# A change to a kernel

A Trainium2 kernel in raw Bass. Each change is traced through the code before it is run; then its result is given, and at the end why.

## The inputs

From the reference program:

~~~python
D_MODEL = 1024
BATCH = 1
SEQ = 512
DEPTH = 2
GRID_W = 64
CTX_LEN = 256
FOUR_GROUPS = 4
FOUR_GC = D_MODEL // 8
FOUR_WIDTH = FOUR_GROUPS * FOUR_GC
NA_HEADS = 8
NA_HEAD_DIM = D_MODEL // 16
NA_WIDTH = NA_HEADS * NA_HEAD_DIM
NA_WIN_ROWS = 8
NA_WIN_COLS = 16
POOL_SIZES = (2, 4, 8, 16)
POOL_GC = D_MODEL // len(POOL_SIZES)
MLP_HIDDEN = 4 * D_MODEL
N_MOD = 6
RMS_EPS = 1e-6
N_EVEN = (DEPTH + 1) // 2
N_ODD = DEPTH // 2
DEPTH_2 = 1
ATTN_HEAD_DIM = 64
ATTN_Q_HEADS = 16
ATTN_KV_HEADS = 2
ATTN_GROUP = ATTN_Q_HEADS // ATTN_KV_HEADS
ATTN_WIDTH = ATTN_Q_HEADS * ATTN_HEAD_DIM
ATTN_KV_WIDTH = ATTN_KV_HEADS * ATTN_HEAD_DIM
WINDOW = 128
ATTN_BLOCK = 128
HGRN_EXPAND = 128
HGRN_HEADS = D_MODEL // HGRN_EXPAND
HGRN_K = HGRN_EXPAND
HGRN_V = D_MODEL // HGRN_HEADS
HGRN_KEY_WIDTH = HGRN_HEADS * HGRN_K
HGRN_WIDTH = HGRN_HEADS * HGRN_V
CHUNK = 64
FFN_HIDDEN = -(-(8 * D_MODEL) // (3 * 256)) * 256
EPS = 1e-6
NEG_INF = -1e30
IN_WIDTH = sum(IN_SPLITS)
def setup_inputs(seed=0):
    out = dict(first_inputs(seed))
    for name, value in second_inputs(seed + 1).items():
        if name != "x":
            out[name + "_2"] = value
    return out
def setup_inputs(seed=0):
    import zlib
    import numpy as np
    out = dict(_drawn_inputs(seed))
    spreads = {}
    factors = {'norm1_g': 5.946,
     'q_norm_g': 8.0,
     'k_norm_g': 8.0,
     'rpb': 8.0,
     'norm_mix_g_2': 4.952,
     'b_in_2': 8.0,
     'attn_sinks_2': 58.927,
     'hgrn_lb_logits_2': 8.0,
     'hgrn_norm_g_2': 8.0,
     'norm_ffn_g_2': 3.247}
    for name, (base, spread) in spreads.items():
        noise = np.random.default_rng([zlib.crc32(name.encode()), seed]).standard_normal(out[name].shape)
        drawn = base * np.exp(spread * noise) if base else spread * noise
        out[name] = __import__('jax').numpy.asarray(drawn.astype(out[name].dtype))
    for name, factor in factors.items():
        out[name] = (out[name] * factor).astype(out[name].dtype)
    return out
~~~

## The kernel

This version passes the check below. Parts that the changes do not touch are left out, as marked.

~~~python
from contextlib import ExitStack
import numpy as np
import concourse.bass as bass
from concourse import mybir
F32 = mybir.dt.float32
F32R = mybir.dt.float32r
ALU = mybir.AluOpType
ACT = mybir.ActivationFunctionType
AX_X = mybir.AxisListType.X
P = 128
D = 1024
KC = D // P
S = 512
# ... lines 14 to 18 left out
KB = 1024
NH, DH = 8, 64
# ... lines 21 to 27 left out
PLAN = [("v", 2), ("k", 2), ("q", 2), ("f", 2), ("wout", 4), ("mlp0", 32), ("pool", 4), ("mlp1", 32),
        ("aq", 4), ("akv", 1), ("ga", 8), ("hgrn", 16), ("gb", 8), ("wout2", 4), ("ffn", 34)]
FIRST, _at = {}, 0
for _name, _n in PLAN:
    FIRST[_name] = _at
# ... lines 33 to 50 left out
def build_program(nc, t):
    es = ExitStack()
    with es:
# ... lines 54 to 56 left out
        def at(name, shape, dt, offset):
            return nc.alloc_sbuf_tensor_at(name, shape, dt, offset=base + offset)
# ... lines 59 to 67 left out
        A = o
# ... lines 69 to 105 left out
        ff = at("ff", [P, 2, 2, S // 2], F32, RAW0 + 24 * KB)
        sc = at("sc", [P, 3, 2, S], F32, A + 68 * KB)
        pT = at("pT", [P, 2, 2, S], F32, A + 80 * KB)
        sq = at("sq", [P, 2, S], F32, A + 80 * KB)
        tt = at("tt", [P, 2, S], F32, A + 84 * KB)
        ysb = at("ysb", [P, 2, 4, P], F32, RAW0 + 12 * KB)
        cw = at("cw", [P, FG, 2 * P], F32, RAW0 + 8 * KB)
        sqs0 = at("sqs0", [P, S], F32, A + 88 * KB)
        sqs1 = at("sqs1", [P, S], F32, A + 72 * KB)
        mask = at("mask", [P, 3, 256], F32, RAW0 + 28 * KB)
        csilb = at("csilb", [P, D], F32, A + 88 * KB)
        rrow = at("rrow", [P, 2, P], F32, A + 74 * KB)
        xrow = at("xrow", [P, 2, P], F32, A + 73 * KB)
        ah = at("ah", [P, KC, S], F32R, A)
        al = at("al", [P, KC, S], F32R, A + 16 * KB)
        mh = at("mh", [P, KC, S], F32R, A + 32 * KB)
        ml = at("ml", [P, KC, S], F32R, A + 48 * KB)
        rsb = at("rsb", [P, S], F32, A + 78 * KB)
        ccol = at("ccol", [P, 2], F32, A + 77 * KB)
        srow = at("srow", [P, BC], F32, A + 75 * KB)
        r1 = at("r1", [P, 2, S], F32, A + 64 * KB)
        v1 = at("v1", [P, 2, S], F32, A + 68 * KB)
        prow = at("prow", [P, FG, BC], F32, A + 88 * KB)
        band = at("band", [P, 3, FG, 144], F32, A)
        zt = at("zt", [P, FG, 4, BC], F32, A + 16 * KB)
        aqT = at("aqT", [P, KC, S], F32, A + 32 * KB)
        akT = at("akT", [P, S], F32, A + 48 * KB)
        av = at("av", [P, 4, P], F32, A + 50 * KB)
        wmask = at("wmask", [P, 2, 256], F32, A + 52 * KB)
# ... lines 135 to 141 stand in the diff
        yh = at("yh", [P, KC, S], F32, A + 32 * KB)
        hq = at("hq", [P, 2, S], F32, A)
        hk = at("hk", [P, 2, S], F32, A + 4 * KB)
        hv = at("hv", [P, 2, 4, 2 * P], F32, A + 8 * KB)
        hg = at("hg", [P, 2, S], F32, A + 86 * KB)
        ex = at("ex", [P, 4, S], F32, A + 16 * KB)
        lf = at("lf", [P, S], F32, A + 24 * KB)
        cum = at("cum", [P, S], F32, A + 26 * KB)
        krt = at("krt", [P, 4, P], F32, A + 28 * KB)
        qb = at("qb", [P, S], F32, A + 30 * KB)
        att = at("att", [P, S], F32, A + 48 * KB)
        st = at("st", [P, 8, P], F32, A + 50 * KB)
        rmask = at("rmask", [P, S], F32, A + 54 * KB)
        cmask = at("cmask", [P, S], mybir.dt.uint32, A + 56 * KB)
        bhrow = at("bhrow", [P, HG_HEADS, P], F32, A + 58 * KB)
        osq = at("osq", [P, S], F32, A + 62 * KB)
        ort = at("ort", [P, S], F32, A + 80 * KB)
        sgm = at("sgm", [P, S], F32, A + 82 * KB)
        onum = at("onum", [P, S], F32, A + 84 * KB)
        gq0 = at("gq0", [P, 2, S], F32, A + 58 * KB)
        gq2 = at("gq2", [P, 2, S], F32, A + 48 * KB)
        gq3 = at("gq3", [P, 2, S], F32, A + 54 * KB)
        gs = at("gs", [P, 2, S], F32, A + 32 * KB)
        gz = at("gz", [P, 2, S], F32, A + 36 * KB)
        fin = at("fin", [P, KC, S], F32, A + 40 * KB)
        bank = [nc.alloc_psum_tensor(f"bank{i}", [P, S], F32) for i in range(8)]
        raw_full = [sem(f"raw_full{i}") for i in range(RAW)]
        split_hi, split_lo = sem("split_hi"), sem("split_lo")
        bank_full = [sem(f"bank_full{i}") for i in range(4)]
# ... lines 171 to 196 left out
        pt_full, pt_copied, o_full, o_hi, o_lo = sem("pt_full"), sem("pt_copied"), sem("o_full"), sem("o_hi"), sem("o_lo")
        square_ready, a_hi, a_lo = sem("square_ready"), sem("a_hi"), sem("a_lo")
        prow_full, prow_ready = sem("prow_full"), sem("prow_ready")
        band_in, yp_full, yp_free = sem("band_in"), sem("yp_full"), sem("yp_free")
        b2_in, lb_ready = sem("b2_in"), sem("lb_ready")
        s2_full, smax2, sink_in, p2_exp, p2_recip, p2_norm = (
            sem("s2_full"), sem("smax2"), sem("sink_in"), sem("p2_exp"), sem("p2_recip"), sem("p2_norm"))
        pt2_full, pt2_copied, o2_full, o2_hi, o2_lo = sem("pt2_full"), sem("pt2_copied"), sem("o2_full"), sem("o2_hi"), sem("o2_lo")
        merged_ready, ga_open = sem("merged_ready"), sem("ga_open")
        GB_GATE = (gq0, sg, gq2, gq3)
        hg_in, att_zero = sem("hg_in"), sem("att_zero")
        q_sig, f_sig, k_done, f_lin, f_log = sem("q_sig"), sem("f_sig"), sem("k_done"), sem("f_lin"), sem("f_log")
        cum_ready, diff_ready, ex_done, qd_done, kd_done, qb_done, kr_done = (
            sem("cum_ready"), sem("diff_ready"), sem("ex_done"), sem("qd_done"), sem("kd_done"), sem("qb_done"), sem("kr_done"))
        krt_full, krt_copied, att_full, att_done, upd_full, st_done, oh_full = (
            sem("krt_full"), sem("krt_copied"), sem("att_full"), sem("att_done"), sem("upd_full"), sem("st_done"), sem("oh_full"))
        osq_ready, osum_full, oroot_ready, orstd_ready, on_ready, on_gated, yh_ready = (
            sem("osq_ready"), sem("osum_full"), sem("oroot_ready"), sem("orstd_ready"), sem("on_ready"), sem("on_gated"), sem("yh_ready"))
        y_hi, y_lo, m_hi, m_lo = sem("y_hi"), sem("y_lo"), sem("m_hi"), sem("m_lo")
        gs_ready, gz_ready, zv_ready, z_hi, z_lo, out_ready = (
            sem("gs_ready"), sem("gz_ready"), sem("zv_ready"), sem("z_hi"), sem("z_lo"), sem("out_ready"))
        out_done = sem("out_done")
        S_BANKS = (4, 5, 0)
        def s_bank(i, e):
            return bank[S_BANKS[(2 * i + e) % 3]]
        def table_of(i):
            return 3 * (i // 4) + (0, 1, 1, 2)[i % 4]
        def table_last(t):
# ... lines 225 to 232 stand in the diff
        ones_h = con[:, C_ONH:C_ONH + P]
        ones_v = con[:, C_ONV:C_ONV + P]
        sel = con[:, C_SEL:C_SEL + 2]
        one_col = con[:, C_ONE:C_ONE + 1]
        eps_col = con[:, C_EPS:C_EPS + 1]
        epsq_col = con[:, C_EPSQ:C_EPSQ + 1]
        def f32(x):
            return x.bitcast(F32)
        def mod(layer, j, k):
            return modc[:, 48 * layer + 8 * j + k:48 * layer + 8 * j + k + 1]
        def place(b, per=0):
            if chunks_of(b, per) == 2:
                return b % 2, 2 * ((b - FIRST["pool"]) // 2)
            return b % 2, 0
        def bank_of(b, half):
            return 2 * (b % 2) + half
        def used(b, q=0, per=0):
            return b // 2 + (per // 2) * q if per else b // 2
        def count(b, q=0, per=0):
            return b + per * q if per else b
        def lows(b, quarter=4, q=0, per=0):
            return 4 * b + quarter + 4 * per * q if per else 4 * b + quarter
        def chunks_of(b, per=0):
            return 2 if not per and FIRST["pool"] <= b < FIRST["pool"] + 4 else KC
        def wait_block(eng, b, q=0, per=0):
            eng.wait_ge(bank_full[bank_of(b, 1)], used(b, q, per) + 1)
        HN = [("k", 0), ("k", 1), ("kc", 0), ("k", 2), ("k", 3), ("q", 0), ("q", 1), ("q", 2), ("q", 3), ("kc", 1)]
        HN_AFTER = {(3, -1): 0, (3, 0): 1, (3, 1): 2, (4, 0): 3, (4, 1): 4, (5, 0): 5, (5, 1): 6, (6, 0): 7, (6, 1): 8, (7, 0): 9}
# ... lines 261 to 332 left out
        def _(sp):
# ... lines 334 to 424 left out
            for j in range(5):
                load(b0 + j, t["w_att2"][j])
                if j == 3:
                    wait_block(sp, b0)
                    sp.dma_start(wmask[:], t["wmask"]).then_inc(b2_in, 16)
                    sp.dma_start(bvrow[:], t["bvrow"]).then_inc(b2_in, 16)
            for j in range(8):
                load(FIRST["ga"] + j, t["w_ga"][j] if j < 4 else t["w_ba"][j - 4])
# ... lines 433 to 455 left out
        def _(act):
            def split(b, q=0, per=0, part=None):
                s = b % RAW
                nk = chunks_of(b, per)
                if part == 1:
                    act.activation(wh[:, b % 2, nk // 2:nk], raw[:, s, nk // 2:nk], ACT.Copy).then_inc(split_hi, 4)
                    return
                act.wait_ge(raw_full[s], 16 * (b // RAW + 1) + 16 * (per // RAW) * q if per else 16 * (b // RAW + 1))
                slot, c = place(b, per)
                if (per or b >= 2) and not c:
                    act.wait_ge(bank_full[bank_of(b, 1)], used(b, q, per))
                if 2 <= b < 4:
                    act.wait_ge(ctx_full, b - 1)
                if part == 0:
                    act.activation(wh[:, b % 2, 0:nk // 2], raw[:, s, 0:nk // 2], ACT.Copy)
                    return
                act.activation(wh[:, slot, c:c + nk], raw[:, s, 0:nk], ACT.Copy).then_inc(split_hi, 4)
            def squares(name, src, ks, n=S):
                i = NORM[name]
                for k in ks:
# ... lines 476 to 481 left out
            def plain_highs(name, ks):
                for k in ks:
# ... lines 484 to 487 left out
            def statistics(name, ks):
                for k in ks:
# ... lines 490 to 497 left out
            def highs(name, shift, hi, n=S):
                for k in range(KC):
                    if name in EARLY and k in (4, 5):
                        split(THIRD[name], part=k - 4)
                    act.wait_ge(t_ready, 8 * FULL[name] + k + 1)
                    if shift is None:
                        ins = act.activation(hi[:, k, :], tt[:, k % 2, 0:n], ACT.Copy)
# ... lines 505 to 515 left out
            def rows_out(u):
                act.wait_ge(rows_full, u + 1)
                act.activation(modrow[:, u % 2, :], bank[4 + u % 2][:, 0:2 * P], ACT.Copy).then_inc(rows_copied, 1)
            def squares_ctx(ks):
                for k in ks:
# ... lines 521 to 523 left out
            split(0)
            for k in range(KC):
                if k < KC - 1:
                    rows_out(k + 1)
                if k == 7:
                    split(1)
# ... lines 530 to 540 left out
            def hn_root(i):
# ... lines 542 to 544 left out
                if HN[i][0] == "q":
                    act.activation(tt[:, i % 2], bank[6][:], ACT.Sqrt, bias=epsq_col, scale=float(DH)).then_inc(hroot_ready, 1)
                else:
                    act.activation(tt[:, i % 2], bank[6][:], ACT.Sqrt, bias=eps_col).then_inc(hroot_ready, 1)
            for b in range(8):
                if b:
                    split(b + 1)
                if b in (1, 2):
                    act.wait_ge(ctx_full, b)
                    act.activation(vc[:, :, BC * (b - 1):BC * b], bank[3 + b][:].rearrange("p (a n) -> p a n", a=2), ACT.Copy).then_inc(ctx_free, 1)
# ... lines 555 to 557 left out
                for half in range(2):
# ... lines 559 to 565 left out
                    if b < 2:
                        act.wait_ge(bank_full[bi], used(b) + 1)
                        act.activation(vnat[:, 2 * half:2 * half + 2, BC * b:BC * b + BC],
                                       bank[bi][:].rearrange("p (a n) -> p a n", a=2), ACT.Copy).then_inc(bank_free[bi], 1)
                    if b >= 6:
# ... lines 571 to 573 left out
                        act.activation(fT[:, 2 * (b - 6) + half, :], bank[bi][:], ACT.Copy).then_inc(bank_free[bi], 1)
            def y_copy(g):
# ... lines 576 to 578 left out
                act.activation(ysb[:, g % 2], bank[1][:].rearrange("p (a n) -> p a n", a=4), ACT.Copy).then_inc(y_ready, 1)
            def sine_copy(g):
# ... lines 581 to 583 left out
                act.activation(sine[:], bank[1][:, DFT_SIN:S], ACT.Copy).then_inc(sine_ready, 1)
            def four_high(g):
                act.wait_ge(four_ready, g + 1)
                act.activation(uh[:, g, :], four[:], ACT.Copy).then_inc(four_hi, 1)
# ... lines 588 to 593 left out
            def copy_pt(i):
                if i >= 2:
                    act.wait_ge(o_full, i - 1)
                for e in range(2):
                    act.wait_ge(pt_full, 2 * i + e + 1)
                    act.activation(pT[:, i % 2, e, :], bank[6 + e][:], ACT.Copy).then_inc(pt_copied, 1)
            def o_high(hp):
                act.wait_ge(o_full, 4 * hp + 4)
                act.activation(uh[:, 4 + hp, :].rearrange("p (r w c) -> p w r c", r=ROWS, c=QC),
                               bank[2 + hp % 2][:].rearrange("p (w r c) -> p w r c", r=ROWS, c=QC), ACT.Copy).then_inc(o_hi, 1)
# ... lines 604 to 618 left out
            for b in range(8, 12):
                split(b + 1)
# ... lines 621 to 623 left out
            split(FIRST["mlp0"] + 1)
            statistics("mlp0", (7,))
            root("mlp0")
            def mlp(layer, after):
                b0 = FIRST[f"mlp{layer}"]
                def group(q, last=False, first=False):
                    for j in range(8):
                        for half in range(2 if j < 4 else 0):
                            bi, m = bank_of(b0 + j, half), 2 * j + half
                            if first and j == 0:
# ... lines 634 to 641 left out
                        if (not last or j < 7) and not (first and j == 0):
                            split(b0 + j + 2, q, 8)
                        if last and j >= 4:
                            if j < 7:
                                statistics(after, (2 * (j - 4), 2 * (j - 4) + 1))
                            else:
                                statistics(after, (6,))
                                split(b0 + 33)
                                statistics(after, (7,))
                group(0, first=True)
# ... lines 652 to 657 left out
            def shift_row(i):
                act.wait_ge(prow_full, i + 1)
                act.activation(prow[:, 2 * i:2 * i + 2, :], bank[4 + i][:].rearrange("p (a n) -> p a n", a=2), ACT.Copy).then_inc(prow_ready, 1)
            split(b0 + 2)
# ... lines 662 to 664 left out
            split(b0 + 3)
# ... lines 666 to 669 left out
            split(FIRST["mlp1"])
            for k in range(KC):
                if k == 2:
                    split(FIRST["mlp1"] + 1)
                pool_squares(k)
            root("mlp1")
            highs("mlp1", lambda k: mod(1, 3, k), uh)
            mlp(1, "mix2")
            root("mix2")
            highs("mix2", None, uh)
            act.wait_ge(lb_ready, 1)
            act.activation(lbs[:, 0, :], lbs[:, 0, :], ACT.Sigmoid).then_inc(lb_ready, 1)
            b0 = FIRST["aq"]
            for j in range(5):
                for half in range(2 if j < 4 else 1):
                    bi = bank_of(b0 + j, half)
                    out, col = (aqT[:, 2 * j + half, :], V_BQ + 2 * j + half) if j < 4 else (akT[:], V_BK)
                    if j == 0:
                        act.wait_ge(bank_free[bi], used(b0) + 1)
                        act.activation(out, tt[:, half], ACT.Identity, bias=vec[:, col:col + 1]).then_inc(first_done, 1)
                        continue
                    act.wait_ge(bank_full[bi], used(b0 + j) + 1)
                    act.activation(out, bank[bi][:], ACT.Identity, bias=vec[:, col:col + 1]).then_inc(bank_free[bi], 1)
                if j:
                    split(b0 + j + 2)
            def exp2(i):
                w = keys2(i % 4)
                act.wait_ge(sink_in, 3 * (i // 4) + min(i % 4, 2) + 1)
                if i >= 2:
                    act.wait_ge(pt2_full, i - 1)
                for e in range(2):
                    act.wait_ge(smax2, 2 * i + e + 1)
                    act.activation(pn2[:, i % 2, e, 0:w + 1], sc2[:, i % 2, e, 0:w + 1], ACT.Exp, scale=-1.0, bias=stat[:, 3 + 10 * (i % 2), e:e + 1],
# ... lines 703 to 724 stand in the diff
                for half in range(2):
                    m = 2 * j + half
                    act.wait_ge(bank_free[bank_of(FIRST["ga"] + 3, 1)], used(FIRST["ga"] + 3) + 1)
                    act.activation(merged[:, m, :], merged[:, m, :], ACT.Sigmoid).then_inc(ga_open, 1)
                if j < 3:
                    split(FIRST["ga"] + 6 + j)
            def gate_b(g):
                b = FIRST["gb"] + g
                for half in range(2):
                    bi, m = bank_of(b, half), 2 * g + half
                    act.wait_ge(bank_full[bi], used(b) + 1)
                    act.activation(GB_GATE[g][:, half], bank[bi][:], ACT.Sigmoid, bias=vec[:, V_BGB + m:V_BGB + m + 1]).then_inc(bank_free[bi], 1)
            def head_exps(n):
                act.wait_ge(diff_ready, 2 * n + 1)
                act.activation(ex[:, 1], ex[:, 0], ACT.Exp, scale=-1.0).then_inc(ex_done, 1)
                act.activation(ex[:, 0], ex[:, 0], ACT.Exp).then_inc(ex_done, 1)
                if n:
                    act.wait_ge(st_done, 7 * n)
                    act.wait_ge(qb_done, n)
                act.activation(ex[:, 2], cum[:], ACT.Exp).then_inc(ex_done, 1)
                act.wait_ge(diff_ready, 2 * n + 2)
                act.activation(ex[:, 3], ex[:, 3], ACT.Exp).then_inc(ex_done, 1)
            def head_gate(n):
                b, half = g_block(n), n % 2
                act.wait_ge(bank_full[bank_of(b, half)], used(b) + 1)
                if n >= 2:
                    act.wait_ge(yh_ready, n - 1)
                act.activation(hg[:, n % 2], bank[bank_of(b, half)][:], ACT.Sigmoid, bias=vec[:, V_BHG + n:V_BHG + n + 1]).then_inc(bank_free[bank_of(b, half)], 1)
# ... lines 753 to 758 left out
            def head_turned(n):
# ... lines 760 to 762 left out
                act.activation(krt[:].rearrange("p a n -> p (a n)"), bank[4][:], ACT.Copy).then_inc(krt_copied, 1)
# ... lines 764 to 787 left out
            for half in range(2):
                act.wait_ge(bank_free[bank_of(FIRST["ga"] + 7, half)], used(FIRST["ga"] + 7) + 1)
            for p in periods(1):
                if is_head(p - 2):
                    head_root(p - 2)
                split(qf_block(p) + 1)
# ... lines 794 to 804 left out
                split(qf_block(p) + 2)
# ... lines 806 to 813 left out
            for k in range(KC):
                if k == 3:
                    split(FIRST["gb"] + 3)
                act.wait_ge(yh_ready, k + 1)
                act.activation(ah[:, k, :], yh[:, k, :], ACT.Copy).then_inc(y_hi, 1)
            gate_b(1)
            for g in (2, 3):
                gate_b(g)
                split(FIRST["gb"] + 2 + g)
            for k in range(KC):
                if k % 2 == 0 and k < 6:
                    split(FIRST["gb"] + 6 + k // 2)
                act.wait_ge(merged_ready, k + 1)
                act.activation(uh[:, k, :], merged[:, k, :], ACT.Copy).then_inc(m_hi, 1)
            for j in range(4):
                split(FIRST["wout2"] + j + 1)
# ... lines 830 to 832 left out
            split(FIRST["ffn"] + 1)
# ... lines 834 to 845 left out
            for j in range(24):
                if j % 12 < 8 and j % 2 == 0:
                    gate_units(j, j - 4 * (j // 12))
                if j:
                    split(b0 + j + 2)
            for j in range(10):
                if j < 6 and j % 2 == 0:
                    gate_units(24 + j, 16 + j)
                if j < 8:
                    split(b0 + 24 + j + 2)
# ... lines 856 to 861 left out
        def _(pool):
            def split(b, q=0, per=0):
                pool.wait_ge(split_hi, lows(b, 4, q, per))
                nk = chunks_of(b, per)
                slot, c = place(b, per)
                for k in range(0, nk, 2):
                    pool.tensor_tensor(wl[:, slot, c + k:c + k + 2], raw[:, b % RAW, k:k + 2], f32(wh[:, slot, c + k:c + k + 2]), ALU.subtract).then_inc(split_lo, 8 // nk)
            def add_squares(name, ks, n=S):
                i, sqs = NORM[name], norm_sqs(name)
                for k in ks:
# ... lines 872 to 881 left out
            split(0)
            split(1)
# ... lines 884 to 907 left out
            for b in range(2, 8):
                split(b)
# ... lines 910 to 921 left out
            split(8)
# ... lines 923 to 929 left out
            for b in range(8, 12):
                split(b + 1)
# ... lines 932 to 934 left out
            def mlp(layer, after):
                def group(q, last=False):
                    for j in range(8):
                        split(FIRST[f"mlp{layer}"] + j + 1, q, 8)
# ... lines 939 to 945 left out
            for b in range(FIRST["pool"], FIRST["pool"] + 4):
                split(b + 1)
            mlp(1, "mix2")
            for b in range(FIRST["aq"], FIRST["hgrn"]):
                split(b + 1)
            with pool.Fori(0, 4) as q:
                for j in range(4):
                    split(FIRST["hgrn"] + j + 1, q, 4)
            for b in range(FIRST["gb"], FIRST["ffn"]):
                split(b + 1)
# ... lines 956 to 959 left out
            with pool.Fori(0, 2) as q:
                for j in range(12):
                    split(FIRST["ffn"] + j + 1, q, 12)
            for j in range(10):
                if j < 9:
                    split(FIRST["ffn"] + 24 + j + 1)
# ... lines 966 to 969 left out
        def _(pe):
            def passes(out, ah_, al_, bh, bl, first, last):
                pe.matmul(out, ah_, bh, start=first, stop=False)
# ... lines 973 to 994 left out
            def product_by_token(b, first=0, nk=KC, ready=None):
                c = place(b)[1]
                for half in range(2):
# ... lines 998 to 1000 left out
                    for a in range(2):
                        tok = slice(P * (2 * half + a), P * (2 * half + a) + P)
                        for k in range(nk):
                            if half == 0 and a == 0:
                                if ready:
                                    ready(first + k)
                                if k % 2 == 0:
                                    pe.wait_ge(split_lo, lows(b, k // 2 + 1 if nk == KC else 4))
                            last = passes(bank[bi][:, BC * a:BC * a + BC], uh[:, first + k, tok], ul[:, first + k, tok], wh[:, b % 2, c + k, :], wl[:, b % 2, c + k, :], k == 0, k == nk - 1)
# ... lines 1010 to 1013 left out
            def rows(out, src, first, last):
                for a in range(S // P):
                    ins = pe.matmul(out[32 * a:32 * a + 32, 0:P], ones_v[:, 0:32], src[:, P * a:P * a + P], start=first, stop=last, skip_group_check=True)
# ... lines 1017 to 1175 left out
            def fourier_y(g):
# ... lines 1177 to 1181 left out
                for part in range(2):
                    for a in range(2):
                        o = 2 * P * part + P * a
                        last = pe.matmul(bank[1][:, o:o + P], ff[:, g % 2, part, P * a:P * a + P], cw[:, g, P * part:P * part + P], start=True, stop=True)
                        if part and not a:
                            pe.matmul(bank[1][0:1, o:o + P], fT[:, g, 256:257], cw[:, g, 0:P], start=True, stop=True)
                last.then_inc(y_full, 1)
            def fourier_out(g, part):
                y, cosine = ysb[:, g % 2], bank[1][:, 0:DFT_SIN]
                if part == 0:
# ... lines 1192 to 1199 left out
            def fourier_step(i):
# ... lines 1201 to 1204 left out
                for part in range(2):
                    if i - 1 - part in Y_STEP:
                        fourier_out(Y_STEP[i - 1 - part], part)
# ... lines 1208 to 1278 left out
            def mlp(layer):
                b0, i = FIRST[f"mlp{layer}"], NORM[f"mlp{layer}"]
                def group(q, first=False):
                    for j in range(8):
                        if first and j == 0:
                            first_product(f"mlp{layer}", b0)
                        elif j < 4:
                            product(b0 + j, uh, ul, q, 8, ready=normed(f"mlp{layer}") if j == (1 if first else 0) else None)
# ... lines 1287 to 1303 left out
            def pool_product(g):
                product_by_token(b0 + g, first=2 * g, nk=2, ready=lambda k: pe.wait_ge(xlo_ready, 8 * PLAIN["pool"] + k + 1))
# ... lines 1306 to 1334 left out
            for m in range(2, KC):
                pool_band(m)
                if m == 5:
                    shift_columns(1)
            mlp(1)
            b0 = FIRST["aq"]
            first_product("mix2", b0)
            for j in range(1, 4):
                product(b0 + j, uh, ul, ready=normed("mix2") if j == 1 else None)
            def half_and_half(b, first_by_token, q=0, per=0):
                pe.wait_ge(split_lo, lows(b, 4, q, per))
                for half in range(2):
                    bi = bank_of(b, half)
                    w = slice(P * half, P * half + P)
                    pe.wait_ge(bank_free[bi], used(b, q, per))
                    if half == (0 if first_by_token else 1):
                        for a in range(4):
                            tok = slice(P * a, P * a + P)
                            for k in range(KC):
                                last = passes(bank[bi][:, P * a:P * a + P], uh[:, k, tok], ul[:, k, tok], wh[:, b % 2, k, w], wl[:, b % 2, k, w], k == 0, k == KC - 1)
                    else:
                        for k in range(KC):
                            last = passes(bank[bi][:], wh[:, b % 2, k, w], wl[:, b % 2, k, w], uh[:, k, :], ul[:, k, :], k == 0, k == KC - 1)
                    last.then_inc(bank_full[bi], 1)
            half_and_half(b0 + 4, False)
            def scores2(i):
                c, n = ITEMS2[i]
                if i == 0:
                    for b in range(b0, b0 + 5):
# ... lines 1364 to 1375 stand in the diff
                if i >= 1:
                    pe.wait_ge(pt2_copied, i)
                for e in range(2):
                    for a in range(keys2(ITEMS2[i][1]) // P):
                        last = pe.transpose(bank[6][:, 2 * P * e + P * a:2 * P * e + P * a + P], pn2[:, i % 2, e, P * a:P * a + P], ident)
                last.then_inc(pt2_full, 1)
            def values2(i):
                c, n = ITEMS2[i]
                if n == 0 and c >= 2:
                    pe.wait_ge(o2_lo, c - 1)
                pe.wait_ge(pt2_copied, i + 1)
# ... lines 1387 to 1393 stand in the diff
                b, half = FIRST["ga"] + g // 2, g % 2
                if i % 4 == 0:
                    pe.wait_ge(split_lo, lows(b))
                    if g:
                        pb = FIRST["ga"] + (g - 1) // 2
                        pe.wait_ge(bank_free[bank_of(pb, (g - 1) % 2)], used(pb) + 1)
                w = slice(P * half, P * half + P)
                for k in (2 * (i % 4), 2 * (i % 4) + 1):
# ... lines 1402 to 1419 stand in the diff
            def attend(n):
                pe.wait_ge(qd_done, n + 1)
                pe.wait_ge(kd_done, n + 1)
                pe.wait_ge(ex_done, 4 * n + 4)
                if n:
                    pe.wait_ge(on_ready, n)
                    pe.wait_ge(osq_ready, n)
                for a in range(4):
                    w = slice(P * a, P * a + P)
                    last = pe.matmul(bank[5][:, w], ex[:, 1, w], ex[:, 0, w], start=True, stop=True)
                last.then_inc(att_full, 1)
                pe.wait_ge(kr_done, n + 1)
                if n:
                    pe.wait_ge(oroot_ready, n)
                for a in range(4):
                    last = pe.transpose(bank[4][:, P * a:P * a + P], ex[:, 3, P * a:P * a + P], ident)
                last.then_inc(krt_full, 1)
            def updates(n):
                pe.wait_ge(krt_copied, n + 1)
                for half in range(2):
                    pe.wait_ge(bank_free[bank_of(v_block(n), half)], used(v_block(n)) + 1)
                for j in range(7):
                    r = slice(64 * (j % 2), 64 * (j % 2) + 64)
                    last = pe.matmul(bank[6 + j % 2][:, P * (j // 2):P * (j // 2) + P], krt[r, j // 2, :],
                                     hv[r, n // 2 % 2, j // 2, P * (n % 2):P * (n % 2) + P], start=True, stop=True)
                last.then_inc(upd_full, 1)
            def outputs(n):
                pe.wait_ge(att_done, n + 1)
                pe.wait_ge(qb_done, n + 1)
# ... lines 1449 to 1509 left out
        def _(dve):
# ... lines 1511 to 1555 left out
            def plain_lows(name, ks):
                hi, lo = plain(name)
                for k in ks:
# ... lines 1559 to 1571 left out
            def mod_dot(m, q=0, per=0, halves=(0, 1)):
                part, col = mod_part(m), mdot[:, m % 2]
                dve.wait_ge(mraw_full[m % 2], 16 * (m // 2 + 1) + 8 * per * q if per else 16 * (m // 2 + 1))
                for a in halves:
                    dve.tensor_tensor_reduce(part[:, a], part[:, a], csilb[:], 1.0, 0.0, ALU.mult, ALU.add, col[:, a:a + 1]).then_inc(mdot_done, 1)
# ... lines 1577 to 1692 left out
            def mlp(layer, after):
                b0, n0 = FIRST[f"mlp{layer}"], 32 * layer
                def group(q, last=False, first=False):
                    for j in range(8):
                        if first and j == 0:
                            first_scale(f"mlp{layer}", b0)
                        if first and layer == 0:
# ... lines 1700 to 1703 left out
                        if first and j == 4:
                            dve.wait_ge(mcol_ready, 16)
                        for half in range(2):
# ... lines 1707 to 1714 left out
                            if first and j == 0:
# ... lines 1716 to 1722 left out
                group(0, first=True)
# ... lines 1724 to 1758 left out
            pooled(1)
            plain_lows("mlp1", (0, 1))
            pool_out(3)
            pooled(2)
            dve.wait_ge(srow_full, 2)
            dve.tensor_copy(srow[:], bank[7][:, 0:BC]).then_inc(srow_ready, 1)
            for m in range(3, KC):
                pooled(m)
                plain_lows("mlp1", (m - 1,))
                if m == 6:
                    dve.wait_ge(ccol_full, 2)
                    dve.tensor_copy(ccol[:], bank[7][:, BC:BC + 2]).then_inc(ccol_ready, 1)
            plain_lows("mlp1", (KC - 1,))
            norm_factor("mlp1")
            norm("mlp1", h, lambda k: gm[:, 4, k:k + 1], lambda k: mod(1, 3, k), uh, ul)
            mlp(1, "mix2")
            dve.tensor_tensor(lbs[:, 0, :], vec[:, V_LB:V_LB + 8], vec[:, V_LB + 8:V_LB + 16], ALU.subtract).then_inc(lb_ready, 1)
            dve.tensor_scalar(lbs[:, 2, :], vec[:, V_BHF:V_BHF + 8], -1.0, None, ALU.mult).then_inc(lb_ready, 0 + 1)
            norm_factor("mix2")
            norm("mix2", h, lambda k: vec[:, V_MIX + k:V_MIX + k + 1], None, uh, ul)
            dve.wait_ge(lb_ready, 3)
            dve.tensor_scalar(lbs[:, 1, :], lbs[:, 0, :], -1.0, 1.0, ALU.mult, ALU.add).then_inc(lb_ready, 1)
            first_scale("mix2", FIRST["aq"])
            b = FIRST["aq"] + 4
            dve.wait_ge(b2_in, 32)
            dve.wait_ge(bank_full[bank_of(b, 1)], used(b) + 1)
            dve.tensor_tensor(av[:], bank[bank_of(b, 1)][:].rearrange("p (a n) -> p a n", a=4),
                              bvrow[:].rearrange("p (a n) -> p a n", a=1).to_broadcast([P, 4, P]), ALU.add).then_inc(bank_free[bank_of(b, 1)], 1)
# ... lines 1787 to 1793 stand in the diff
                if n < 3:
# ... lines 1795 to 1801 stand in the diff
                dve.reciprocal(stat[:, 9 + 10 * (i % 2), :], stat[:, 7 + 10 * (i % 2), :]).then_inc(p2_recip, 1)
                dve.wait_ge(p2_recip, i + 1)
                for e in range(2):
                    w = keys2(ITEMS2[i][1])
                    dve.tensor_scalar(pn2[:, i % 2, e, 0:w], pn2[:, i % 2, e, 0:w], stat[:, 9 + 10 * (i % 2), e:e + 1], None, ALU.mult).then_inc(p2_norm, 1)
            def o2_low(c):
                dve.wait_ge(o2_hi, c + 1)
                dve.tensor_tensor(al[:, c, :], bank[c % 2][:], f32(ah[:, c, :]), ALU.subtract).then_inc(o2_lo, 1)
            def gate_out(g):
# ... lines 1811 to 1826 stand in the diff
                    b, m = FIRST["ga"] + 4 + j, 2 * j + half
                    bi = bank_of(b, half)
                    dve.wait_ge(bank_full[bi], used(b) + 1)
                    dve.wait_ge(ga_open, m + 1)
                    dve.tensor_tensor(merged[:, m, :], bank[bi][:], merged[:, m, :], ALU.mult).then_inc(bank_free[bi], 1)
            def merged_low(k):
                dve.wait_ge(m_hi, k + 1)
                dve.tensor_tensor(ul[:, k, :], merged[:, k, :], f32(uh[:, k, :]), ALU.subtract).then_inc(m_lo, 1)
            def second_branch():
                for j in range(4):
                    for half in range(2):
                        b, m = FIRST["gb"] + 4 + j, 2 * j + half
                        bi = bank_of(b, half)
                        dve.wait_ge(bank_full[bi], used(b) + 1)
                        if half == 0:
                            dve.wait_ge(bank_free[bank_of(FIRST["gb"] + j, 1)], used(FIRST["gb"] + j) + 1)
                        if m >= 2:
                            dve.wait_ge(merged_ready, m - 1)
                        dve.tensor_tensor(mt[:, half], bank[bi][:], GB_GATE[j][:, half], ALU.mult).then_inc(bank_free[bi], 1)
                        dve.wait_ge(bank_free[bi], used(b) + 1)
                        dve.tensor_tensor(merged[:, m, :], merged[:, m, :], mt[:, half], ALU.add).then_inc(merged_ready, 1)
                        if m:
                            merged_low(m - 1)
                merged_low(KC - 1)
            def head_out(n):
                b = g_block(n)
                dve.wait_ge(on_ready, n + 1)
                dve.wait_ge(bank_free[bank_of(b, n % 2)], used(b) + 1)
                dve.tensor_tensor(onum[:], onum[:], hg[:, n % 2], ALU.mult).then_inc(on_gated, 1)
# ... lines 1856 to 2004 left out
def layout(i):
# ... lines 2006 to 2020 left out
    pairs = (np.arange(8)[:, None, None] + 8 * np.arange(2)[None, :, None]) * DH + np.arange(DH)
    pairs = pairs.reshape(-1)
    w, b = i["w_in_2"][0], i["b_in_2"][0]
    aq, akv, hq, hf, hi, hg, ga, gb = (slice(x, y) for x, y in zip((0, 1024, 1280, 2304, 3328, 4352, 5376, 6400), (1024, 1280, 2304, 3328, 4352, 5376, 6400, 7424)))
    t["vecs"] = np.concatenate([by_feature(x) for x in (
        i["norm1_g"], i["norm2_g"], np.tile(i["q_norm_g"][0], 2), np.tile(i["k_norm_g"][0], 2), i["norm_mix_g_2"], i["norm_ffn_g_2"],
        i["norm_final_g_2"], i["pool_scale"], i["hgrn_norm_g_2"], b[aq][pairs], b[1024:1152], b[ga], b[gb], b[hq], b[hf], b[hg],
# ... lines 2028 to 2031 left out
    t["w_ga"], t["w_gb"] = blocks(w[:, ga]), blocks(w[:, gb])
# ... lines 2033 to 2048 left out
    con[:64, C_ONH:C_ONH + 64] = con[64:, C_ONH + 64:C_ONH + 128] = 1 / DH
    con[:, C_ONE] = 1
    con[:, C_EPS] = EPS
    con[:, C_EPSQ] = EPS * DH
# ... lines 2053 to 2085 left out
    t["wmask"] = np.stack([np.where(k <= q, 0, 8 * NEG), np.where((k > q) & (k <= q + P), 0, 8 * NEG)], axis=1).astype(f)
# ... lines 2087 to 2101 left out
~~~

## The check

Each version is built for the chip and then run in the instruction-level simulator with its race detector on. The run must end, and the outputs must be finite and agree with the reference within bounds. A version can fail by a data race, a semaphore race, a deadlock, NaN or inf, wrong values, a read of memory that it has not written, or a refusal by the build. The simulator fills memory that was never written with NaN and refuses most reads of bytes that still belong to an earlier tile. The race detector takes semaphore waits and drains, with what follows from them, as order. Queue order serves between TensorE's matmuls and transposes, except in the row-tile case below; on another engine it does not order a compute instruction's write after an earlier compute instruction's read, whatever the distance. It also counts as data races, when nothing orders them, two engines on one PSUM bank and 32-partition quadrant, reads included; two matmuls from different row tiles of one tiling mode into one bank and quadrant; and two Pool instructions in which different Q7 cores both read or both write the same 16 partitions, the cores being counted from each operand's start partition. A wait on an engine's compute instruction covers its earlier compute instructions. Most reads of SBUF or PSUM bytes last written under another tensor's name are refused, padding included.

## Change 1, to the kernel above

~~~diff
--- before.py
+++ after.py
@@ -135,7 +135,7 @@
         bvrow = at("bvrow", [P, P], F32, A + 54 * KB)
         sc2 = at("sc2", [P, 2, 2, 260], F32, A + 55 * KB)
         pn2 = at("pn2", [P, 2, 2, 260], F32, A + 59 * KB + 256)
-        pT2 = at("pT2", [P, 2, S], F32, A + 80 * KB)
+        pT2 = at("pT2", [P, 4, S], F32, A + 80 * KB)
         merged = at("merged", [P, KC, S], F32, A + 64 * KB)
         sg = at("sg", [P, 2, S], F32, A + 80 * KB)
         mt = at("mt", [P, 2, S], F32, A + 84 * KB)
@@ -225,8 +225,10 @@
             return 4 * (t // 3) + (0, 2, 3)[t % 3]
         DOT_STEP = {2: (6, 0), 3: (6, 1), 6: (7, 0), 7: (7, 1), 10: (8, 0), 11: (8, 1), 14: (9, 0), 15: (9, 1)}
         Y_STEP = {1: 0, 5: 1, 9: 2, 13: 3}
-        S2_BANKS = [(4, 5), (2, 3)]
         ITEMS2 = [(c, n) for c in range(KC) for n in range(4)]
+        def s2_part(i, e):
+            n = i % 4
+            return bank[((4, 5), (2, 3))[n // 2][e]][:, 2 * P * (n % 2):2 * P * (n % 2) + keys2(n)]
         def keys2(n):
             return 2 * P if n else P
         ident = con[:, C_ID:C_ID + P]
@@ -703,22 +705,26 @@
                                    accum_out=stat[:, 7 + 10 * (i % 2), e:e + 1]).then_inc(p2_exp, 1)
             def copy_pt2(i):
                 act.wait_ge(pt2_full, i + 1)
-                if i >= 2:
-                    act.wait_ge(o2_full, i - 1)
+                if i >= 4:
+                    act.wait_ge(o2_full, i - 3)
                 w = keys2(ITEMS2[i][1])
-                act.activation(pT2[:, i % 2].rearrange("p (e n) -> p e n", e=2)[:, :, 0:w], bank[6][:].rearrange("p (e n) -> p e n", e=2)[:, :, 0:w], ACT.Copy).then_inc(pt2_copied, 1)
+                act.activation(pT2[:, i % 4].rearrange("p (e n) -> p e n", e=2)[:, :, 0:w], bank[6][:].rearrange("p (e n) -> p e n", e=2)[:, :, 0:w], ACT.Copy).then_inc(pt2_copied, 1)
             def o2_high(c):
                 act.wait_ge(o2_full, 4 * c + 4)
                 act.activation(ah[:, c, :], bank[c % 2][:], ACT.Copy).then_inc(o2_hi, 1)
-            for i in range(len(ITEMS2) + 2):
-                if i >= 2:
-                    copy_pt2(i - 2)
-                if i < len(ITEMS2):
-                    exp2(i)
-                if i >= 8 and i % 4 == 0:
-                    o2_high(i // 4 - 2)
-                if i >= 8 and i % 8 in (2, 3) and i < len(ITEMS2):
-                    split(FIRST["ga"] + 1 + i // 8, part=i % 8 - 2)
+            for c in range(KC):
+                exp2(4 * c)
+                exp2(4 * c + 1)
+                if c >= 2 and c % 2 == 0:
+                    split(FIRST["ga"] + 1 + c // 2)
+                if c:
+                    o2_high(c - 1)
+                copy_pt2(4 * c)
+                exp2(4 * c + 2)
+                copy_pt2(4 * c + 1)
+                exp2(4 * c + 3)
+                copy_pt2(4 * c + 2)
+                copy_pt2(4 * c + 3)
             o2_high(KC - 1)
             split(FIRST["ga"] + 5)
             for j in range(4):
@@ -1364,12 +1370,12 @@
                         for half in range(2):
                             pe.wait_ge(bank_free[bank_of(b, half)], used(b) + 1)
                     pe.wait_ge(first_done, 2 * EARLY["mix2"] + 2)
-                if i >= 2:
-                    pe.wait_ge(smax2, 2 * (i - 1))
+                if i >= 4:
+                    pe.wait_ge(smax2, 2 * ((i - 4) // 2 * 2 + 2))
                 ks = P * max(0, n - 1)
                 for e in range(2):
                     r = slice(64 * e, 64 * e + 64)
-                    last = pe.matmul(bank[S2_BANKS[i % 2][e]][:, 0:keys2(n)], aqT[r, c, P * n:P * n + P], akT[r, ks:ks + keys2(n)], start=True, stop=True)
+                    last = pe.matmul(s2_part(i, e), aqT[r, c, P * n:P * n + P], akT[r, ks:ks + keys2(n)], start=True, stop=True)
                 last.then_inc(s2_full, 1)
             def turn2(i):
                 pe.wait_ge(p2_norm, 2 * (i + 1))
@@ -1387,7 +1393,7 @@
                 for e in range(2):
                     for a in range(keys2(n) // P):
                         last = pe.matmul(bank[c % 2][64 * e:64 * e + 64, P * n:P * n + P], av[:, max(0, n - 1) + a, 64 * e:64 * e + 64],
-                                         pT2[:, i % 2, P * (2 * e + a):P * (2 * e + a) + P], start=(a == 0), stop=(a == keys2(n) // P - 1))
+                                         pT2[:, n, P * (2 * e + a):P * (2 * e + a) + P], start=(a == 0), stop=(a == keys2(n) // P - 1))
                 last.then_inc(o2_full, 1)
             def gate_part(i):
                 g = i // 4
@@ -1402,18 +1408,17 @@
                     last = passes(bank[7][:], wh[:, b % 2, k, w], wl[:, b % 2, k, w], uh[:, k, :], ul[:, k, :], k == 0, k == KC - 1)
                 if i % 4 == 3:
                     last.then_inc(bank_full[bank_of(b, half)], 1)
-            def items2(first, n):
-                return [i for i in range(first, first + n) if 0 <= i < len(ITEMS2)]
-            for p in range(len(ITEMS2) // 2 + 2):
-                for i in items2(2 * p, 2):
-                    scores2(i)
-                for i in items2(2 * p - 4, 2):
-                    values2(i)
-                for e in range(2):
-                    for i in items2(2 * p + e, 1):
-                        gate_part(i)
-                    for i in items2(2 * p - 2 + e, 1):
-                        turn2(i)
+            for c in range(KC + 1):
+                if c < KC:
+                    for n in range(4):
+                        scores2(4 * c + n)
+                if c:
+                    for n in range(4):
+                        values2(4 * c - 4 + n)
+                if c < KC:
+                    for n in range(4):
+                        gate_part(4 * c + n)
+                        turn2(4 * c + n)
             pe.wait_ge(p2_norm, 2 * len(ITEMS2))
             for j in range(4, 8):
                 product(FIRST["ga"] + j, ah, al, ready=(lambda k: pe.wait_ge(o2_lo, k + 1)) if j == 4 else None)
@@ -1787,7 +1792,7 @@
             sinks = vec[:, V_SINK:V_SINK + 16].rearrange("p (e c) -> p c e", e=2)
             def row_max2(i):
                 c, n = ITEMS2[i]
-                dve.wait_ge(s2_full, i + 1)
+                dve.wait_ge(s2_full, i // 2 * 2 + 2)
                 if i >= 2:
                     dve.wait_ge(p2_exp, 2 * (i - 1))
                 w = keys2(n)
@@ -1795,7 +1800,7 @@
                     dve.tensor_scalar(sc2[:, i % 2, :, w], sinks[:, c, :], -1.0, None, ALU.mult).then_inc(sink_in, 1)
                     dve.wait_ge(sink_in, 3 * c + n + 1)
                 for e in range(2):
-                    dve.tensor_tensor_reduce(sc2[:, i % 2, e, 0:w], bank[S2_BANKS[i % 2][e]][:, 0:w], wmask[:, min(n, 1), 0:w], -DH ** -0.5,
+                    dve.tensor_tensor_reduce(sc2[:, i % 2, e, 0:w], s2_part(i, e), wmask[:, min(n, 1), 0:w], -DH ** -0.5,
                                              sc2[:, i % 2, e, w:w + 1], ALU.add, ALU.min, stat[:, 3 + 10 * (i % 2), e:e + 1]).then_inc(smax2, 1)
             def total2(i):
                 dve.wait_ge(p2_exp, 2 * i + 2)
@@ -1811,16 +1816,20 @@
                 b, half = FIRST["ga"] + g // 2, g % 2
                 dve.wait_ge(bank_full[bank_of(b, half)], used(b) + 1)
                 dve.tensor_scalar(merged[:, g, :], bank[7][:], vec[:, V_BGA + g:V_BGA + g + 1], None, ALU.add).then_inc(bank_free[bank_of(b, half)], 1)
-            for i in range(len(ITEMS2) + 1):
-                if i >= 4 and i % 4 == 0:
-                    gate_out(i // 4 - 1)
-                if i < len(ITEMS2):
-                    row_max2(i)
-                if i >= 1:
-                    total2(i - 1)
-                if i >= 8 and i % 4 == 1:
-                    o2_low(i // 4 - 2)
-            o2_low(KC - 2)
+            for c in range(KC):
+                if c:
+                    gate_out(c - 1)
+                row_max2(4 * c)
+                row_max2(4 * c + 1)
+                total2(4 * c)
+                row_max2(4 * c + 2)
+                total2(4 * c + 1)
+                row_max2(4 * c + 3)
+                if c:
+                    o2_low(c - 1)
+                total2(4 * c + 2)
+                total2(4 * c + 3)
+            gate_out(KC - 1)
             o2_low(KC - 1)
             for j in range(4):
                 for half in range(2):
~~~

### Trace

1. Hunks in order.
- `pT2` grows from [P,2,S] to [P,4,S] at A+80 KB.
- `S2_BANKS` is replaced by `s2_part(i, e)`: n=0,1 share banks 4/5, n=2,3 share banks 2/3, at column 256·(n%2).
- ScalarE: `copy_pt2` uses slot i%4 and `o2_full >= i-3`; the loop is reordered per c; `split` is now whole, at even c.
- TensorE `scores2`: new `smax2` wait, output `s2_part`.
- `values2` reads `pT2[:, n]`.
- The TensorE loop is grouped per c.
- VectorE `row_max2`: `s2_full >= i//2*2+2`, reads `s2_part`.
- The VectorE loop is reordered, with `gate_out(7)` after it.

2. Does the larger `pT2` overlap something live? 4×512×4 B = 8 KB, so it spans 80–88 KB. `merged` spans 64–80 KB, `pn2` ends at 59 KB+256+4160 B = 64832 B < 65536 B. The new bytes 84–88 KB were `tt[:, 0..1]`, last read by ScalarE in the aq block (`act.activation(out, tt[:, half], ...).then_inc(first_done, 1)`). `copy_pt2(2)` waits `pt2_full >= 3`, which follows `scores2(0)` with `pe.wait_ge(first_done, 2 * EARLY["mix2"] + 2)`. VectorE's earlier uses of `tt` precede its `row_max2` and are covered through `p2_norm`. `hg` at 86 KB is first written in `head_gate`, after the `ga`+7 waits, which follow all `values2` on TensorE. `mt` comes later still. `values2` reads columns P·(2e+a), a < w/P, exactly those the copy wrote under the name `pT2`. No overlap is open.

3. Score banks. n=0: columns 0:128 of banks 4, 5; n=1: 256:512; n=2, 3 likewise 0:256 and 256:512 of banks 2, 3. All lie within 512. Each matmul is `start=True, stop=True`; the Trainium skill, "PSUM — Partial Sum Buffer", states that such a start clears bits and leaves data, so item 0's scores survive item 1. e=0 uses rows 0–63 and always lands in bank 4 or 2; e=1 uses rows 64–127, bank 5 or 3. No bank gets two row tiles.

4. Can VectorE read a score bank while TensorE writes it? `row_max2(0)` and `(1)` need `s2_full >= 2`, both writes to banks 4/5 done; `(2)`, `(3)` need 4; i=31 needs 32, the total. Next writes: `scores2(4)`, `(5)` wait `smax2 >= 4` (items 0, 1 read); `(6)`, `(7)` wait 8 (items 2, 3); i=31 waits 2·(13·2+2) = 56, items through 27, and bank 2/3's previous readers are 26, 27. Both directions are closed.

5. `pT2` reuse: `copy_pt2(4)` writes slot 0 after `o2_full >= 1`, i.e. `values2(0)`; i=31 needs 28, `values2(27)`, slot 3. Correct. Bank 6: `turn2(i)` waits `pt2_copied >= i`, the copy waits `pt2_full >= i+1`; unchanged.

6. Run c=0 for a cycle. TensorE: scores 0–3, then gate_part/turn2 0..3. `turn2(0)` needs `p2_norm >= 2`: VectorE row_max 0, 1, total2(0) after exp2(0). `row_max2(2)` needs `p2_exp >= 2`. `exp2(2)` needs `pt2_full >= 1`, met by turn2(0); `copy_pt2(0)` stands before it. `turn2(1)` needs copy 0 and total2(1). `exp2(3)` follows copy 1 and needs `pt2_full >= 2`. `turn2(2)` needs total2(2), after row_max2(3) (`p2_exp >= 4`). `turn2(3)` needs copy 2, after exp2(3). Every wait is met.

7. c=1. TensorE: scores 4–7 (`smax2` 4 and 8, reached), values 0–3 (`pt2_copied` up to 4). VectorE: `gate_out(0)` needs gate_part(3), done at c=0. `exp2(4)` needs `pt2_full >= 3`, `exp2(5)` 4. `o2_high(0)` needs `o2_full >= 4`, independent of later ScalarE work. `o2_low(0)` follows it. `gate_part(4)` waits on `gate_out(0)`'s `bank_free`. `values2(8)` at c=3 waits `o2_lo >= 1`; in general values of group g need `o2_low(g-2)`, issued at VectorE c=g-1. It covers `o2_high` through `o2_hi`, so banks 0/1 are closed.

8. Are the splits placed without a cycle? Let G = `FIRST["ga"]`. The aq loop issues split(b0+6) = G+1. New loop: c=2 → G+2, c=4 → G+3, c=6 → G+4; the old one gave the same three. A whole split increments `split_hi` by 4, as part 0 plus part 1 did. split(G+2) waits `bank_full[bank_of(G+2,1)] >= used(G+2)`, block G's half 1, g=1, raised at gate_part(7) in c=1. gate_part(8) and (12) need block G+1 only. gate_part(16) needs G+2, split at c=2. split(G+4) at c=6 needs g=5, done at c=5. No cycle. GpSimd's `wl` write follows `split_hi`.

9. Shared semaphores. `bank_free` of `ga` halves is raised in order of g by `gate_out`, once each, 8 in total, as in the old loop (i=4..32). `o2_low` runs c=0..7, 8 increments; `o2_high` 0..7. `sink_in`: waits 3c+n+1 in row_max order, unchanged. Later ga+4.. products write banks 0–3 through `bank_of`: `pe.wait_ge(p2_norm, 64)` covers reads of 2/3. `product` itself is left out. G+4: FIRST ga = 82+5 = 87, b = 91, banks 2/3; b = 92 uses banks 0/1, after all k waits `o2_lo >= 8`.

10. VectorE neighbours on `sc2`, `pn2`, `stat`. `row_max2(i)` writes `sc2[i%2]` and stat 3/13 after `p2_exp >= 2(i-1)`, exp2(i-2) done. For n=3 the sink column 256 of slot 1 comes from n=1; intact. `exp2(i)` writes `pn2[i%2]` and stat 7/17 after `pt2_full >= i-1`: turn2(i-2), which waited `p2_norm` of total2(i-2), covering its reads. total2(i) writes stat 9/19, previously read by total2(i-2); it waits `p2_exp >= 2i+2`, and exp2(i) follows turn2(i-2), so the write is ordered by semaphores. The order row_max2(4c+1) before total2(4c) touches different slots. `gate_out(7)` waits gate_part(31), which needs split G+3 and gate_out(6). Closed.

11. Bank 7: gate_part(4g) waits gate_out(g-1)'s read; gate_out waits `bank_full`. Is the first use of banks 2/3 ordered? `scores2(0)` waits `bank_free` for all five aq blocks. Banks 0/1, first written by values2(0) and values2(4), follow the same waits. After the loop, ScalarE's sigmoid on `merged` waits gate_out(7).

12. Weighing. No cycle, count mismatch or open access was found; operands stay TensorE→PSUM, ScalarE PSUM→SBUF, VectorE with one PSUM input. The riskiest new access is two items sharing a score bank, closed by `dve.wait_ge(s2_full, i // 2 * 2 + 2)` and `pe.wait_ge(smax2, 2 * ((i - 4) // 2 * 2 + 2))`; next is `pT2` over `tt`, closed by the `first_done` wait. The version is expected to pass.

Verdict before the run: it passes the check (chance of passing: 85 in 100).

### Result

The version passed the check. It also gave the right result on a Trainium2 chip.

## Why change 1 passed

A near version failed with a data race:

~~~text
PsumBankConflict: PSUM bank conflict (core 0): DVE READ(bank4) and the earlier PE WRITE(bank4) both use PSUM bank 4, partitions 0-31, and nothing orders them: the earlier instruction is PE instruction #5018 and engine DVE is only synchronized with PE instructions through #5017.
Prior Instruction I-7848 :  PE Matmult out=[dt.float32@bank4_set+256:[[512, 128], [1, 256]]] in=[dt.float32@akT_118_set:[[512, 64], [1, 256]], dt.float32@aqT_117_set+128:[[4096, 64], [1, 128]]] start_tensor_calc=True stop_tensor_calc=True tile_size=(64, 128) tile_position=(0, 0) 
[cut]
~~~

From that version to this one:

~~~diff
--- before.py
+++ after.py
@@ -1372,5 +1372,5 @@
                     pe.wait_ge(first_done, 2 * EARLY["mix2"] + 2)
                 if i >= 4:
-                    pe.wait_ge(smax2, 2 * (i - 3))
+                    pe.wait_ge(smax2, 2 * ((i - 4) // 2 * 2 + 2))
                 ks = P * max(0, n - 1)
                 for e in range(2):
@@ -1793,5 +1793,5 @@
             def row_max2(i):
                 c, n = ITEMS2[i]
-                dve.wait_ge(s2_full, i + 1)
+                dve.wait_ge(s2_full, i // 2 * 2 + 2)
                 if i >= 2:
                     dve.wait_ge(p2_exp, 2 * (i - 1))
~~~

The easiest place to break was `s2_part`, which puts two items into one PSUM bank: items 0 and 1 go to bank 4 for e=0, at columns 0:128 and 256:512. The Trainium skill, "PSUM — Partial Sum Buffer", states the deciding rule: two engines on one bank and quadrant collide even at different columns, so the guard goes by bank.

`dve.wait_ge(s2_full, i // 2 * 2 + 2)` gives that guard: `row_max2(0)` waits for 2, both items written. The near version had `dve.wait_ge(s2_full, i + 1)`, which is 1 for i=0. Its message names I-7848, a matmul into `bank4_set+256` from `aqT_117_set+128` with unshifted `akT`: c=0, n=1, e=0, so `scores2(1)`. VectorE was synchronized only through #5017, the last matmul of `scores2(0)`. The reader's line is cut from the message, but only `row_max2(0)` at e=0 reads bank 4 on `s2_full >= 1` alone; `row_max2(1)` waits for 2. In the passing kernel `S2_BANKS[i % 2]` sent item 1 to banks 2 and 3, so `i + 1` sufficed.

The other direction is closed by `pe.wait_ge(smax2, 2 * ((i - 4) // 2 * 2 + 2))`, which is 4 at i=4. The near version's `2 * (i - 3)` is 2 there, but that opened no race: `scores2(4)` follows `turn2(3)` on TensorE, whose wait `p2_norm >= 8` covers `total2(3)` and with it `row_max2(0)` to `row_max2(3)`. The `s2_full` line alone decides the result.

The trace in hindsight. Step 4 decided it: it checked both waits per bank, with right values (2, 4, 32; 4, 8, 56). It did not note that the `p2_norm` wait of `turn2` already orders the next writes.

Step 2 is right in "The new bytes 84–88 KB were `tt[:, 0..1]`" but incomplete: `tt` spans 84–88 KB, and `pT` (80–88), `mt` (84–88), `onum` (84–86) and `hg` (86–90) share them; `pT` and `onum` went unchecked, and the pass settles it.

Step 8's "g=1, raised at gate_part(7)" holds for any value of FIRST["ga"]. Step 9 is false in "FIRST ga = 82+5 = 87": `PLAN` sums to 80 before `aq`, so FIRST["ga"] is 85 and the blocks are 89 and 90; the parity is the same, so the banks it names stand.

Step 9 leaned on the left-out `product`; step 2 on left-out uses of `tt` and the `EARLY` table. The run closes these doubts for the race detector.

To carry over. When a change packs two matmul outputs into different columns of one PSUM bank and quadrant, recompute both waits per bank: the reader must be ordered after every write into that bank that does not itself wait for the read, and the next writer after the last read of it.
